# A change to a kernel

A Trainium2 kernel in raw Bass. Each change is traced through the code before it is run; then its result is given, and at the end why.

## The inputs

From the reference program:

~~~python
D_MODEL = 2048
BATCH = 1
SEQ = 512
DEPTH = 2
DEC_BATCH = 1
DEC_SEQ = 32
PAST_LEN = 256
CHUNK = 64
QBLOCK = 128
HEAD_DIM = 128
GROUP_W = D_MODEL // 4
H_FOX = GROUP_W // HEAD_DIM
H_BAND = GROUP_W // HEAD_DIM
H_SWA_Q = GROUP_W // HEAD_DIM
H_SWA_KV = H_SWA_Q // 2
H_MEM = 4
MEM_HD = GROUP_W // H_MEM
N_MEM = 256
BAND_PREV = 8
BAND_CTX = BAND_PREV * CHUNK
SWA_WINDOW = 128
SWA_PREV = SWA_WINDOW // CHUNK
REL_CLIP = 128
ROPE_THETA = 10000.0
LN_EPS = 1e-5
FORGET_BIAS_INIT = 3.0
NEG_INF = -1e30
ALPHA = (2 * DEPTH) ** 0.25
BETA = (8 * DEPTH) ** -0.25
FOX_W = H_FOX * HEAD_DIM
BAND_W = H_BAND * HEAD_DIM
SWA_Q_W = H_SWA_Q * HEAD_DIM
SWA_KV_W = H_SWA_KV * HEAD_DIM
MEM_W = H_MEM * MEM_HD
IN_SIZES = (FOX_W, FOX_W, FOX_W, H_FOX, BAND_W, BAND_W, BAND_W, SWA_Q_W, SWA_KV_W, SWA_KV_W, MEM_W, D_MODEL)
IN_TOTAL = sum(IN_SIZES)
kernel_name = 'hybrid_streaming_encoder_step'
~~~

The reference program's inputs, by name, type and shape:

~~~text
x_prompt: float32 [1, 512, 2048]
x_sample: float32 [1, 32, 2048]
cache_fox_k: float32 [2, 1, 256, 4, 128]
cache_fox_v: float32 [2, 1, 256, 4, 128]
cache_fox_logf: float32 [2, 1, 256, 4]
cache_band_k: float32 [2, 1, 256, 4, 128]
cache_band_v: float32 [2, 1, 256, 4, 128]
cache_swa_k: float32 [2, 1, 128, 2, 128]
cache_swa_v: float32 [2, 1, 128, 2, 128]
cache_mem_k: float32 [2, 1, 256, 4, 128]
cache_mem_v: float32 [2, 1, 256, 4, 128]
mem_prompt: float32 [1, 256, 2048]
ln_in_g: float32 [2048]
ln_in_b: float32 [2048]
w_in: float32 [2, 2048, 6660]
b_f: float32 [2, 4]
rel_bias: float32 [2, 4, 257]
sinks: float32 [2, 4]
w_mem_kv: float32 [2, 2048, 1024]
w_out: float32 [2, 2048, 2048]
ln_g: float32 [2, 2048]
ln_b: float32 [2, 2048]
~~~

## The kernel

This version passes the check below. Parts that the changes do not touch are left out, as marked.

~~~python
from contextlib import ExitStack
from itertools import count
import concourse.bass as bass
from concourse import mybir
ALU = mybir.AluOpType
ACT = mybir.ActivationFunctionType
F32 = mybir.dt.float32
F32R = mybir.dt.float32r
AX_X = mybir.AxisListType.X
P = 128
DM = 2048
KC = DM // P
SEQ, DEC, PAST = 512, 32, 256
TOK = SEQ + DEC
# ... lines 15 to 17 left out
HD = 128
GH = 4
HEADS = 4 * GH
ALPHA = (2 * DEPTH) ** 0.25
EPS = 1e-5
SCALE = HD ** -0.5
NEG = -1e30
RELW = SEQ + P
TILES = [(i * P, P) for i in range(SEQ // P)] + [(SEQ, DEC)]
# ... lines 27 to 41 left out
BLOCKS = ["s1", "s3", "a11", "d1", "a12", "d2", "s2", "s4", "a22"]
PRODUCTS = ["p1", "p2", "c11", "p5", "p7", "p6", "c22", "std12", "p3", "std21", "p4"]
BLOCKS_FIRST = ["a11", "a12", "d1", "d2", "s1", "s3", "s2", "s4", "a22"]
# ... lines 45 to 47 left out
V_UNITS = 2 * GH + PAIRS
K_LOADS = 2 * GH + PAIRS + GH
Q_SPLITS = 3 * GH
class Group:
    def __init__(self, blocks, cached, own, place, sink=False):
        self.blocks, self.cached, self.own, self.place, self.sink = blocks, cached, own, place, sink
        self.width = [P * len(b) for b in blocks] + [P * cached + own]
        self.at = [sum(w + 1 for w in self.width[:i]) for i in range(NT)]
        self.order = [i for _, _, i in place]
CAUSAL = [list(range(i + 1)) for i in range(4)]
FOX = Group(CAUSAL, 2, DEC, [(1, 0, 2), (1, 384, 0), (2, 0, 1), (0, 0, 3), (3, 0, 4)])
BAND = Group(CAUSAL, 2, DEC, [(1, 0, 2), (1, 384, 0), (2, 0, 1), (0, 0, 3), (3, 0, 4)])
SWA = Group([[0], [0, 1], [1, 2], [2, 3]], 1, DEC, [(0, 0, 1), (0, 256, 2), (1, 0, 3), (1, 256, 0), (2, 0, 4)], sink=True)
MEM = Group([[0, 1]] * 4, 2, 0, [(0, 0, 0), (0, 256, 1), (1, 0, 2), (1, 256, 3), (2, 0, 4)])
SW = sum(w + 1 for w in FOX.width)
PTW = 10 * P + 3 * DEC
# ... lines 64 to 76 left out
DVE_PLAN = [
    [("w1", 0), ("sum", 1), ("sum", 2), ("w", 0), ("sum", 3), ("sum", 4), ("w", 1), ("rstd", 0), ("norm", 0),
     ("w", 2), ("norm", 1), ("norm", 2), ("norm", 3), ("norm", 4), ("w", 3), ("sample", 0), ("x", 0), ("x", 1),
     ("w", 4), ("x", 2), ("mv", 4), ("x", 3), ("w", 5), ("x", 4), ("x", 5), ("mv", 5), ("x", 6), ("x", 7),
     ("low", 0), ("low", 1), ("low", 2), ("low", 3), ("low", 4), ("mv", 6), ("low", 5), ("low", 6), ("low", 7),
     ("blocks", 0), ("mv", 7), ("sums", 0), ("blocks", 1)],
    [("rstd", 0), ("norm", 0), ("w", 0), ("norm", 1), ("late", 0), ("w", 1), ("low", 0), ("norm", 2), ("norm", 3),
     ("w", 2), ("low", 1), ("norm", 4), ("low", 2), ("low", 3), ("w", 3), ("norm", 5), ("low", 4), ("w", 4),
     ("norm", 6), ("norm", 7), ("low", 5), ("w", 5), ("mv", 4), ("low", 6), ("low", 7), ("mv", 5),
     ("mv", 6), ("blocks", 0), ("mv", 7), ("sums", 0), ("blocks", 1)]]
# ... lines 87 to 116 left out
        self.eng, self.sem, self.base, self.k = eng, sem, 0, 0
# ... lines 118 to 127 left out
def encoder_step(nc, wt, wff, bff, x_t, mem_t, fox_k, fox_v, fox_logf, band_k, band_v, swa_k, swa_v, mem_k, mem_v,
                 rel_pad, sinks, ln_gt, ln_bt, ident_d, causal_d, swa_mask_d, cos_d, sin_d,
                 y_o, fk_o, fv_o, fl_o, bk_o, bv_o, sk_o, sv_o, mk_o, mv_o):
    with ExitStack() as ctx:
        top = [nc.sbuf_base]
        top[0] += -top[0] % 64
        def sb_at(name, shape, off, dt=F32):
            return nc.alloc_sbuf_tensor_at(name, shape, dt, offset=off)
        def sb(name, shape, dt=F32):
# ... lines 137 to 139 left out
            off = top[0]
            top[0] += size + -size % 64
            return sb_at(name, shape, off, dt)
        def sem(name):
            return ctx.enter_context(nc.semaphore(name))
        GB = ctx.enter_context(nc.psum_tensor("GB", [P, 4, 512], F32))
        AB = ctx.enter_context(nc.psum_tensor("AB", [P, 4, 512], F32))
        XH = sb("XH", [P, KC, TOK], F32R)
        XT = sb_at("XT", [P, NT - 1, DM], top[0])
        XL = sb("XL", [P, KC, TOK], F32R)
        TH = sb_at("TH", [P, 4, KS, HALF], top[0], F32R)
        TLOW = sb_at("TLOW", [P, KC, TOK], top[0], F32R)
# ... lines 152 to 155 left out
        lnb_at = top[0]
        XTS = sb_at("XTS", [P, DM], top[0])
        LNB = sb("LNB", [P, 5, TOK])
        ones = sb("ones", [P, P])
        arena = top[0]
        MTH = sb("MTH", [P, KC, NMEM], F32R)
        MTR = sb_at("MTR", [P, KC, NMEM], top[0])
        MTL = sb("MTL", [P, KC, NMEM], F32R)
        arena_end, top[0] = top[0], arena
        KT = sb("KT", [P, TOK])
        CT = sb_at("CT", [P, HALF], top[0])
        CU = sb_at("CU", [P, HALF], top[0] + 4 * HALF)
        QT = sb("QT", [P, TOK])
# ... lines 169 to 179 stand in the diff
        top[0] = arena_end
        MT = sb_at("MT", [P, 2, NMEM], top[0])
        MVN = sb_at("MVN", [P, 2, NMEM], top[0] + 8 * NMEM)
        AE = sb_at("AE", [P, 2, KS, P], top[0], F32R)
        XR = sb("XR", [P, 2, TOK])
        ident = sb("ident", [P, P])
        causal = sb("causal", [P, P])
        swam = sb("swam", [P, 2 * P])
        OS = sb_at("OS", [P, TOK], top[0])
        cos = sb("cos", [P, TOK])
        A3 = sb_at("A3", [P, KS, P], top[0])
        sin = sb("sin", [P, TOK])
        snk = sb("snk", [P, DEPTH * GH])
# ... lines 193 to 202 left out
        XST = sb("XST", [P, 6, NT])
        assert top[0] <= nc.sbuf_usable_end, (top[0], nc.sbuf_usable_end)
        SPL = sb_at("SPL", [P, 5, TOK], lnb_at, F32R)
# ... lines 206 to 208 left out
        RSTD, NMR, VE, SCR = LNB[:, 0, :], LNB[:, 1, :], LNB[:, 3, :], LNB[:, 4, :]
        NR = LNB[0:GH, 0:2, :].rearrange("p s c -> p (s c)")[:, 0:SEQ + PAST + DEC]
# ... lines 211 to 214 left out
        nc_rows = nc.dram_tensor("nc_rows", (GH, SEQ + PAST + DEC), F32, kind="Internal").ap()
# ... lines 216 to 286 left out
        pt = sem("pt")
        pte = sem("pte")
        vt = sem("vt")
        ve = sem("ve")
        vse = sem("vse")
        pv = sem("pv")
        oe = sem("oe")
        kh = sem("kh")
        k_low = sem("k_low")
        qh = sem("qh")
        eg = sem("eg")
        gd = sem("gd")
        oh = [sem("oh0"), sem("oh1")]
        ol = [sem("ol0"), sem("ol1")]
        zh = sem("zh")
        raw_a = [sem("raw_a0"), sem("raw_a1")]
        raw_d = [sem("raw_d0"), sem("raw_d1")]
        w_sum = sem("w_sum")
        b_hi = sem("b_hi")
        b_lo = sem("b_lo")
        b_pe = sem("b_pe")
# ... lines 308 to 313 stand in the diff
        q_low = sem("q_low")
        o_head = sem("o_head")
        ld_o = sem("ld_o")
        ld_rope = sem("ld_rope")
        egl = sem("egl")
        gdl = sem("gdl")
        c_dl = sem("c_dl")
        c_df = sem("c_df")
        c_da = sem("c_da")
        c_dc = sem("c_dc")
        c_al = sem("c_al")
        s_one = sem("s_one")
        block = ctx.enter_context(nc.Block())
        N_CONST = 6
# ... lines 328 to 337 left out
        def bank(p, name):
            if p % SW_PAIRS == 0 and name in ("c22", "p5", "p7", "p6"):
                return AB[:, ("p5", "p7", "p6", "c22").index(name), 0:HALF]
            at = {"p1": 0, "p6": 0, "p2": 1, "c11": 1, "c22": 1, "p5": 2, "std12": 2, "p3": 2}.get(name, 3)
            return GB[:, at, 0:HALF]
        slots = {"s1": 0, "s3": 1, "a11": 2, "s2": 2, "a12": 3, "s4": 3}
        def weight_block(name):
            if name == "a22":
                return AE[:, 0, :, :], AE[:, 1, :, :]
            if name in ("d1", "d2"):
                at = slice(0, 2 * KS) if name == "d1" else slice(2 * KS, KC)
                return WH[:, 1, at, :], WL[:, 1, at, :]
            at = slice(KS * slots[name], KS * (slots[name] + 1))
            return WH[:, 0, at, :], WL[:, 0, at, :]
        def weight_source(name):
            return {"a11": WR[:, 0, UPPER, :], "a12": WR[:, 0, LOWER, :], "a22": WR[:, 1, LOWER, :],
                    "d1": WR[:, 0, FULL, :], "d2": WR[:, 1, FULL, :], "s1": WR[:, 1, UPPER, :],
                    "s2": WR[:, 1, UPPER, :], "s3": A3[:, :, :], "s4": WR[:, 0, LOWER, :]}[name]
# ... lines 356 to 361 stand in the diff
            held, = own(eng, count)
            eng.wait_ge(s_one, 1)
            eng.wait_ge(sem, held)
        @block.sync
        def _(sp):
            sp.dma_start(WR[:, 0, :, :], wt[0]).then_inc(raw[0], 16)
            for p in range(NQ):
                cs = slice(p * KC // NQ, (p + 1) * KC // NQ)
                sp.dma_start(MTR[:, cs, :], mem_t[:, cs, :]).then_inc(ld_mem[p], 16)
            def load_rows(i):
                t0, r = TILES[i]
                sp.dma_start(token_rows(i), x_t[t0:t0 + r, :]).then_inc(s_x[i], 16)
            def load_first(n):
# ... lines 375 to 398 left out
            def load_pair(l, i):
# ... lines 400 to 407 left out
                for s, name in ((0, "d1"), (1, "d2")):
# ... lines 409 to 427 left out
        def _(pe):
            def gemm_half(n, s, hf, free):
# ... lines 430 to 432 left out
                for i, (w, x) in enumerate(((WH, XH), (WL, XH), (WH, XL))):
# ... lines 434 to 442 left out
            def out_tile(n, s, hf, free, split=None, middle=None):
# ... lines 444 to 447 left out
                for at, (i, k) in enumerate(order):
# ... lines 449 to 465 left out
            def scores(g, u, fl=None):
                if g is FOX:
                    pe.wait_ge(flr, fl)
                for j, (b, col, i) in enumerate(g.place):
# ... lines 470 to 473 left out
                    if i < 4:
                        ks = g.blocks[i][0] * P
                        parts.append((col, g.width[i], KH[:, ks:ks + g.width[i]], KL[:, ks:ks + g.width[i]]))
                    else:
                        w = P * g.cached
                        parts.append((col, w, KCH[:, 0:w], KCL[:, 0:w]))
                        if g.own:
                            parts.append((col + w, DEC, KH[:, SEQ:TOK], KL[:, SEQ:TOK]))
                    for at, w, k_hi, k_lo in parts:
                        for p, (q, k) in enumerate(((QH, k_hi), (QH, k_lo), (QL, k_hi))):
                            mm = pe.matmul(AB[0:r, b, at:at + w], q[:, t0:t0 + r], k, start=(p == 0), stop=(p == 2))
                    if j == len(g.place) - 1 or g.place[j + 1][0] != b:
                        mm.then_inc(sc[b], 1)
            def turn_probs(g, u):
# ... lines 488 to 493 stand in the diff
                    if j in (3, 7) or (j == len(blocks) - 1 and j < 7):
                        mm.then_inc(pt, 1)
                for b in range(g.cached):
                    mm = pe.transpose(AB[:, 2, 256 + DEC * b:256 + DEC * (b + 1)],
                                      S[0:DEC, g.at[4] + P * b:g.at[4] + P * (b + 1)], ident[0:DEC, 0:DEC])
                if g.own:
                    at = g.at[4] + P * g.cached
                    mm = pe.transpose(AB[0:DEC, 2, 320:320 + DEC], S[0:DEC, at:at + DEC], ident[0:DEC, 0:DEC])
                return mm
            def turn_v():
                mm = pe.transpose(AB[0:DEC, 2, 352:352 + P], VT[:, SEQ:TOK], ident[:, :])
                mm.then_inc(pt, 1)
# ... lines 506 to 512 stand in the diff
                    pe.wait_ge(ve, vu + 1)
# ... lines 514 to 525 stand in the diff
                                   start=(b == 0), stop=(b == g.cached - 1 and not g.own))
                if g.own:
                    mm = pe.matmul(AB[:, 2, 0:DEC], V[0:DEC, 4, :], PT[0:DEC, 10 * P + 2 * DEC:10 * P + 3 * DEC],
                                   start=False, stop=True)
                mm.then_inc(pv, 1)
            def product(out, weights, x_hi, x_lo, start=True, stop=True):
                hi_part, lo_part = weights
                chunks = x_hi.shape[1]
                for k in range(chunks):
                    for i, (w, x) in enumerate(((hi_part, x_hi), (lo_part, x_hi), (hi_part, x_lo))):
                        mm = pe.matmul(out, w[:, k, :], x[:, k, :], start=(start and k == 0 and i == 0),
                                       stop=(stop and k == chunks - 1 and i == 2))
                mm.then_inc(b_pe, 1)
            def two_tiles(l, p, after_p2=None, after_p3=None, after_std21=None):
# ... lines 540 to 547 left out
                def first_products():
                    pe.wait_ge(b_lo, made(p, "a11"))
                    if p:
                        pe.wait_ge(c_out, taken(p - 1, "u2"))
                    product(bank(p, "p1"), weight_block("a11"), *x_block(UPPER, 0))
                    pe.wait_ge(b_lo, made(p, "a12"))
                    if p:
                        pe.wait_ge(c_out, taken(p - 1, "c22"))
                    product(bank(p, "p2"), weight_block("a12"), *x_block(LOWER, 0), stop=False)
                    if after_p2 is not None:
                        after_p2()
                    pe.wait_ge(b_lo, made(p, "d1"))
                    product(bank(p, "c11"), weight_block("d1"), *x_block(FULL, 0), start=False)
# ... lines 561 to 567 left out
                if p % SW_PAIRS == 0:
# ... lines 569 to 571 left out
                    plain("std12", "d1", 1, False)
# ... lines 573 to 588 left out
                pe.wait_ge(c_copy, copied(p, "p5"))
                plain("std12", "d1", 1, False)
                last_of_upper()
                if after_p3 is not None:
                    after_p3()
                pe.wait_ge(c_out, taken(p, "v7"))
                plain("std21", "d2", 0, False)
                if after_std21 is not None:
                    after_std21()
                sum_product("p4", "a22", 3, start=False)
            def head(g, l, i, u, kl, vu):
                a, b = l * SW_PAIRS + 2 * i, l * SW_PAIRS + 2 * i + 1
                def all_scores():
                    pe.wait_ge(k_low, kl + 1)
# ... lines 603 to 615 stand in the diff
                gemm(n, m, 2, 0)
                pe.wait_ge(k_low, kl + 1)
                pe.wait_ge(zf[1], m + 1)
                scores(SWA, u)
                gemm(n, m, 2, 1)
                gemm(n, m, 3, 0)
                turn_probs(SWA, u)
                pe.wait_ge(zf[0], m + 2)
                turn_v()
                gemm(n, m, 3, 1)
                mix(SWA, u, kl, vu)
                gemm(n, m, 4, 0)
                pe.wait_ge(zf[1], m + 2)
# ... lines 629 to 631 left out
                turn_probs(SWA, u + 1).then_inc(pt, 1)
                gemm(n, m, 5, 1)
                mix(SWA, u + 1, kl, vu)
                pe.wait_ge(zf[0], m + 3)
                pe.wait_ge(k_low, kl + 2)
                scores(MEM, u + 2)
                gemm(n, m, 6)
                turn_probs(MEM, u + 2).then_inc(pt, 1)
                gemm(n, m, 7, 0)
                mix(MEM, u + 2, kl + 1, dm=dm)
                pe.wait_ge(zf[1], m + 3)
                pe.wait_ge(k_low, kl + 3)
# ... lines 644 to 646 left out
                turn_probs(MEM, u + 3).then_inc(pt, 1)
                gemm(n, m, 8, 1)
                mix(MEM, u + 3, kl + 2, dm=dm + 1)
# ... lines 650 to 653 left out
            def mean_of_first(cols, banks):
                for b, c in zip(banks, cols):
                    mm = pe.matmul(AB[:, b, 0:HALF], ones[:, :], OY[:, 0, c], start=True, stop=True)
                mm.then_inc(mu0, 1)
            def statistics(r, hs):
# ... lines 659 to 661 left out
                for i, total in enumerate((SUM1, SUM2)):
                    for h in hs:
                        mm = pe.matmul(AB[:, 2 * i + h, 0:HALF], ones[:, :], total[:, half(h)], start=True, stop=True)
                mm.then_inc(st, 1)
            def forget(l, hs, middle):
# ... lines 667 to 672 left out
                for h in hs:
                    for k in range(KC):
                        for i, w in enumerate((0, GH)):
                            mm = pe.matmul(AB[0:GH, h, 0:HALF], WFF[:, k, w:w + GH], XH[:, k, half(h)],
# ... lines 677 to 679 left out
                for k in range(KC):
                    pe.wait_ge(xl, NG * rnd + k // GC + 1)
                    for h in hs:
                        mm = pe.matmul(AB[0:GH, h, 0:HALF], WFF[:, k, 0:GH], XL[:, k, half(h)],
# ... lines 684 to 696 left out
            def turn_x(c):
                if c == 0:
                    pe.wait_ge(s_turn, 16 * N_TURN)
                    pe.wait_ge(x_norm, NT)
                    for k in range(KC):
                        mm = pe.transpose(AB[:, 3, DEC * k:DEC * (k + 1)], XTS[0:DEC, P * k:P * (k + 1)],
                                          ident[0:DEC, 0:DEC])
# ... lines 704 to 706 left out
                for i in range(NT - 1):
                    mm = pe.transpose(AB[:, c % 3, P * i:P * (i + 1)], XT[:, i, P * c:P * (c + 1)], ident[:, :])
                mm.then_inc(x_turn, 1)
            def mem_tile(l, j, turned, middle=None):
# ... lines 711 to 713 left out
                for i, (w, x) in enumerate(((WH, MTH), (WL, MTH), (WH, MTL))):
# ... lines 715 to 728 left out
            for l in range(DEPTH):
# ... lines 730 to 743 left out
                for gi, g in enumerate((FOX, BAND)):
# ... lines 745 to 766 left out
        @block.scalar
        def _(act):
            chain = Chain(act, c_al)
            def w_hi(n, s, m):
                act.wait_ge(raw[s], 16 * m)
                act.copy(WH[:, s, :, :], WR[:, s, :, :]).then_inc(hi, 1)
            def tile_done(n, m, j, ahead=True):
                act.wait_ge(zd, n + j + 2)
                if ahead:
                    w_hi(n + j + 2, j % 2, m + j // 2 + 1)
            def exps(g, u, kl=None):
                for j, i in enumerate(g.order):
                    act.wait_ge(mk, 5 * u + j + 1)
                    r, w = TILES[i][1], g.width[i] + g.sink
# ... lines 781 to 786 stand in the diff
            def take_o(u, c):
                act.wait_ge(pv, 2 * u + 3)
                act.copy(OY[:, c, 0:SEQ], AB[:, 3, :]).then_inc(oe, 1)
                act.wait_ge(pv, 2 * u + 4)
                act.copy(OY[:, c, SEQ:TOK], AB[:, 2, 0:DEC]).then_inc(oe, 1)
            def gate_exp(s, u):
                act.wait_ge(gd, u + 1)
                act.activation(split2(ES[:, :]), z2(s), ACT.Tanh, scale=0.5).then_inc(eg, 1)
            def last_gate_exp(h):
                act.activation(ES[:, half(h)], GB[:, 2 + h, 0:HALF], ACT.Tanh, scale=0.5).then_inc(egl, 1)
            def o_hi(c, h):
                act.copy(XH[:, c, half(h)], OY[:, c, half(h)]).then_inc(oh[h], 1)
            def take_v_tile(vu):
                act.wait_ge(o_v, 16 * (vu + 1))
                act.copy(split2(VT[:, :]), z2(0)).then_inc(zf[0], 1)
            def k_hi(kl, w, cached):
                act.copy(KH[:, 0:w], KT[:, 0:w])
                act.wait_ge(ld_kc, 16 * (kl + 1))
                act.copy(KCH[:, 0:P * cached], KTC[:, 0:P * cached]).then_inc(kh, 1)
            def block_hi(p, name):
                freed = {"s1": (p - 1, "p5"), "s3": (p - 1, "p7"), "a11": (p - 1, "p6"), "d1": (p - 1, "std12"),
                         "a12": (p - 1, "p3"), "d2": (p - 1, "std21"), "a22": (p - 1, "p4"), "s2": (p, "p1"),
                         "s4": (p, "p2")}[name]
                if freed[0] >= 0:
                    act.wait_ge(b_pe, ran(*freed))
                if name in ("s1", "s2", "s3", "s4"):
                    act.wait_ge(w_sum, 4 * p + ("s3", "s1", "s2", "s4").index(name) + 1)
                elif name in ("d1", "d2"):
                    act.wait_ge(raw_d[name == "d2"], 16 * (p + 1))
                else:
                    act.wait_ge(raw_a[name == "a22"], 16 * (p + 1))
                act.copy(weight_block(name)[0], weight_source(name)).then_inc(b_hi, 1)
            def copy_product(p, name):
# ... lines 820 to 824 left out
                act.copy(dst[:, :], bank(p, name)).then_inc(c_copy, 1)
            def first_blocks(l):
                p, n = l * SW_PAIRS, l * LT + MEM_TILES
                act.wait_ge(zd, n)
                block_hi(p, "a11")
                block_hi(p, "a12")
                act.wait_ge(zd, n + 1)
                for name in ("d1", "d2", "s1", "s3"):
                    block_hi(p, name)
            def x_sum_hi(l, i):
                act.wait_ge(x_sums, 4 * l + i + 1)
                source, hi_part, _ = x_piece(i)
                act.copy(hi_part, source).then_inc(x_thi, 1)
            def take_head(i, u, l):
# ... lines 839 to 841 left out
                act.copy(OS[:, 0:SEQ], AB[:, 3, :]).then_inc(oe, 1)
                act.wait_ge(pv, 2 * u + 4)
                act.copy(OS[:, SEQ:TOK], AB[:, 2, 0:DEC]).then_inc(oe, 1)
            def head(g, l, i, u, vu, kl):
                a, b, last = l * SW_PAIRS + 2 * i, l * SW_PAIRS + 2 * i + 1, i == 2 * GH - 1
                copy_product(a, "p1")
                block_hi(a, "s2")
                block_hi(a, "s4")
# ... lines 850 to 853 left out
                block_hi(a, "a22")
                copy_product(a, "p5")
                block_hi(b, "s1")
                block_hi(b, "s3")
                for name in ("a11", "d1", "a12"):
                    block_hi(b, name)
                act.wait_ge(c_out, taken(a, "c12"))
                if g is FOX:
                    act.wait_ge(o_fl, 16 * (l + 1))
                    act.wait_ge(o_rows, 16 * (l + 1))
                act.copy(KH, KT[:, :])
                act.wait_ge(ld_kc, 16 * (kl + 1))
                act.copy(KCH, KTC[:, :]).then_inc(kh, 1)
                block_hi(b, "d2")
                act.wait_ge(c_out, taken(a, "c21"))
                act.mul(QH, GA[:, :], SCALE).then_inc(qh, 1)
                copy_product(b, "p1")
                block_hi(b, "s2")
                block_hi(b, "s4")
                block_hi(b, "a22")
                exps(g, u)
                copy_product(b, "p5")
                if not last:
# ... lines 877 to 889 stand in the diff
            def pair(n, m, u, vu, kl, dm, j, l):
                if j == 0:
                    act.wait_ge(b_pe, ran((l + 1) * SW_PAIRS - 1, "p4"))
                w_hi(n + 1, 1, m)
                tile_done(n, m, 0)
                act.wait_ge(zf[0], m + 1)
                k_hi(kl, TOK, SWA.cached)
                tile_done(n, m, 1)
                exps(SWA, u)
                tile_done(n, m, 2)
                take_v_tile(vu)
                take_v(vu)
                tile_done(n, m, 3)
# ... lines 903 to 906 left out
                act.wait_ge(ld_km, 16 * (dm + 1))
                k_hi(kl + 1, NMEM, MEM.cached)
# ... lines 909 to 913 left out
                act.wait_ge(ld_km, 16 * (dm + 2))
                k_hi(kl + 2, NMEM, MEM.cached)
# ... lines 916 to 945 left out
            def mem_hi(r):
                for p in range(NQ):
                    cs = slice(p * KC // NQ, (p + 1) * KC // NQ)
                    act.wait_ge(ld_mem[p], 16 * (r + 1))
                    act.copy(MTH[:, cs, :], MTR[:, cs, :]).then_inc(m_hi, 1)
            def take_shift(rnd, banks, cols):
                act.wait_ge(mu0, rnd + 1)
                act.mul(SHIFT[:, cols], AB[:, banks[0], 0:HALF], KC).then_inc(sh, 1)
# ... lines 954 to 957 left out
            def seed(r, h):
                rnd, cols = sums(r, h), half(h)
                act.wait_ge(st, rnd + 1)
                act.activation(SCR[:, cols], AB[:, h, 0:HALF], ACT.Square).then_inc(m2, 1)
# ... lines 962 to 964 left out
            def x_chunk(r, h, c, split=True):
# ... lines 966 to 971 left out
                if split:
                    act.copy(XH[:, c, cols], OY[:, c, cols]).then_inc(xh, 1)
# ... lines 974 to 976 left out
            def gate_weights(l):
                act.copy(WFF[:, :, 0:GH], WFR[:, l * KC:(l + 1) * KC, :]).then_inc(ffh, 1)
            def mem_done(l, j):
# ... lines 980 to 988 left out
                act.copy(MT[:, s, :], GB[:, 2 * s, 0:NMEM]).then_inc(zf[s], 1)
# ... lines 990 to 1007 left out
            def first_sample():
                act.wait_ge(x_smp, 1)
                act.copy(XH[:, :, SEQ:TOK], OY[:, :, SEQ:TOK]).then_inc(x_smph, 1)
            def first_hi(g):
                for c in range(g * GC, (g + 1) * GC):
                    act.wait_ge(nx, c + 1)
                    act.copy(XH[:, c, 0:SEQ], OY[:, c, 0:SEQ]).then_inc(xh, 1)
# ... lines 1015 to 1020 left out
            for l in range(DEPTH):
# ... lines 1022 to 1055 left out
                for gi, g in enumerate((FOX, BAND)):
# ... lines 1057 to 1108 left out
        def _(dve):
            chain = Chain(dve, c_da)
            def w_lo(n, s):
                dve.wait_ge(hi, n + 1)
                dve.tensor_tensor(WL[:, s, :, :], WR[:, s, :, :], WH[:, s, :, :].bitcast(F32),
                                  ALU.subtract).then_inc(lo, 1)
            def soft_in(g, u, l=None, j=None, k=0, after={}):
                if g is FOX:
                    dve.wait_ge(bdr, 2 * (l * GH + j + 1))
                if g is BAND:
                    dve.wait_ge(bmr, l * GH + j + 1)
                for place, (b, col, i) in enumerate(g.place):
                    t0, r = TILES[i]
                    w, at = g.width[i], g.at[i]
                    dve.wait_ge(sc[b], (l * 2 * GH + (GH if g is BAND else 0) + j if b == 3 else u) + 1)
                    src, dst = AB[0:r, b, col:col + w], S[0:r, at:at + w]
                    def add(c0, c1, bias, ):
                        chain.step(dve.tensor_tensor(dst[:, c0:c1], src[:, c0:c1], bias, ALU.add))
                    if g is FOX:
# ... lines 1128 to 1134 left out
                    elif g is BAND:
# ... lines 1136 to 1145 left out
                        chain.step(dve.tensor_copy(dst, src))
                    if g.sink:
                        at_s = l * GH + j * 2 + k
                        chain.step(dve.tensor_copy(S[0:r, at + w:at + w + 1], snk[0:r, bass.ds(at_s, 1)]))
                    chain.wait()
                    dve.tensor_reduce(nmx[0:r, i:i + 1], S[0:r, at:at + w + g.sink], AX_X, ALU.max,
                                      negate=True).then_inc(mk, 1)
                    if place in after:
                        after[place]()
            def soft_out(g, u):
                dve.wait_ge(ex, 5 * u + 5)
                chain.link(dve.reciprocal(rsum[:, 0:NT], esum[:, 0:NT]))
                for i in g.order:
# ... lines 1159 to 1164 stand in the diff
                    dve.wait_ge(pt, 3 * u + b + 1)
                    w = P * min(4, n - 4 * b)
                    dve.tensor_copy(PT[:, 512 * b:512 * b + w], AB[:, b, 0:w]).then_inc(pte, 1)
                dve.wait_ge(pt, 3 * u + 3)
                if n > 8:
                    dve.tensor_copy(PT[:, 8 * P:n * P], AB[:, 2, 0:(n - 8) * P])
                ins = dve.tensor_copy(PT[:, 10 * P:10 * P + DEC * g.cached], AB[:, 2, 256:256 + DEC * g.cached])
                if g.own:
                    ins = dve.tensor_copy(PT[0:DEC, 10 * P + 2 * DEC:PTW], AB[0:DEC, 2, 320:320 + DEC])
                ins.then_inc(pte, 1)
                if vu is not None:
                    dve.tensor_copy(V[0:DEC, 4, :], AB[0:DEC, 2, 352:352 + P]).then_inc(vse, 1)
            def gate(s, u, c, zf_n):
# ... lines 1178 to 1184 left out
            def rope(s, dst, sw, k_before=None):
                h = HD // 2
                chain.step(dve.tensor_copy(split2(sw[0:h, :]), z2(s)[h:HD]))
                chain.step(dve.tensor_copy(split2(sw[h:HD, :]), z2(s)[0:h]))
# ... lines 1189 to 1196 left out
                else:
                    chain.link(add)
                    chain.link(dve.tensor_copy(QH, dst[:, :]))
                    dve.tensor_tensor(QL, dst[:, :], QH.bitcast(F32), ALU.subtract).then_inc(zf[s], 1)
            def k_lo(kl, w, cached):
                dve.wait_ge(kh, kl + 1)
                dve.tensor_tensor(KL[:, 0:w], KT[:, 0:w], KH[:, 0:w].bitcast(F32), ALU.subtract)
                dve.tensor_tensor(KCL[:, 0:P * cached], KTC[:, 0:P * cached], KCH[:, 0:P * cached].bitcast(F32),
                                  ALU.subtract).then_inc(k_low, 1)
            def q_lo(s, qn):
                dve.wait_ge(qh, qn + 1)
                dve.scalar_tensor_tensor(split2(QL), z2(s), SCALE, split2(QH.bitcast(F32)), ALU.mult, ALU.subtract) \
                    .then_inc(zf[s], 1)
            def weight_sum(p, name):
                a11, a12 = weight_source("a11"), weight_source("a12")
                a21, a22 = weight_source("s1"), weight_source("a22")
                if name == "s3":
                    for s in range(2):
                        dve.wait_ge(raw_a[s], 16 * (p + 1))
                    ins = dve.tensor_tensor(A3[:, :, :], a11, a21, ALU.subtract)
                elif name == "s1":
                    ins = dve.tensor_tensor(a21, a21, a22, ALU.add)
                elif name == "s2":
                    dve.wait_ge(b_hi, made(p, "s1"))
                    ins = dve.tensor_tensor(a21, a21, a11, ALU.subtract)
                else:
                    dve.wait_ge(w_sum, 4 * p + 3)
                    dve.wait_ge(b_hi, made(p, "a12"))
                    ins = dve.tensor_tensor(a12, a12, a21, ALU.subtract)
                ins.then_inc(w_sum, 1)
            def block_lo(p, name):
                hi_part, lo_part = weight_block(name)
                dve.wait_ge(b_hi, made(p, name))
                dve.tensor_tensor(lo_part, weight_source(name), hi_part.bitcast(F32), ALU.subtract).then_inc(b_lo, 1)
# ... lines 1231 to 1264 left out
            def x_sum_low(l, i):
# ... lines 1266 to 1268 left out
                dve.tensor_tensor(lo_part, source, hi_part.bitcast(F32), ALU.subtract).then_inc(x_tlo, 1)
# ... lines 1270 to 1274 left out
            def head(g, l, i, u, vu, kl):
# ... lines 1276 to 1281 left out
                dve.wait_ge(o_k, 16 * (vu + 1))
# ... lines 1283 to 1291 left out
                block_lo(b, "a11")
                take_product(a, "c22", GA[:, half(1)])
                block_lo(b, "d1")
                take_product(a, "c12", KT[:, half(1)])
                block_lo(b, "a12")
                k_lo(kl, TOK, g.cached)
                take_product(a, "c21", GA[:, half(0)])
                dve.wait_ge(qh, l * Q_SPLITS + i + 1)
                dve.scalar_tensor_tensor(QL, GA[:, :], SCALE, QH.bitcast(F32), ALU.mult, ALU.subtract) \
                    .then_inc(q_low, 1)
                second_blocks(b)
                def first_values():
                    dve.wait_ge(o_v, 16 * (vu + 1))
                    take_product(b, "c11", VT[:, half(0)])
                soft_in(g, u, l, i % GH, after={1: first_values})
                take_product(b, "u2")
                dve.wait_ge(q_low, l * 2 * GH + i + 1)
                take_product(b, "v7", GA[:, half(0)])
                take_product(b, "w", GA[:, half(1)])
                if not last:
                    weight_sum(b + 1, "s3")
                    weight_sum(b + 1, "s1")
                soft_out(g, u)
                take_product(b, "c22", GA[:, half(1)])
                if not last:
                    for name in ("s1", "s3", "a11", "d1"):
                        block_lo(b + 1, name)
                take_product(b, "c12", VT[:, half(1)])
                if last:
# ... lines 1321 to 1327 stand in the diff
                at = half(h)
                dve.wait_ge(egl, 2 * l + h + 1)
                ga = dve.scalar_tensor_tensor(GA[:, at], ES[:, at], 1.0, GB[:, 2 + h, 0:HALF], ALU.add, ALU.mult)
                if h == 0:
                    ga.then_inc(zf[1], 1)
                    dve.wait_ge(zf[1], zf_n)
                    dve.wait_ge(oe, 2 * HEADS * (l + 1) + 2)
                else:
                    chain.link(ga)
                out = dve.scalar_tensor_tensor(OY[:, KC - 1, at], OY[:, KC - 1, at], 0.5, GA[:, at], ALU.mult,
                                               ALU.mult)
                out.then_inc(gdl, 1)
                if h == 1:
                    dve.wait_ge(gdl, 2 * l + 2)
                    dve.sem_inc(gd, 1)
                    dve.sem_inc(eg, 1)
            def o_lo(c, h, l):
                dve.wait_ge(oh[h], c + (l * KC + 1))
                dve.tensor_tensor(XL[:, c, half(h)], OY[:, c, half(h)], XH[:, c, half(h)].bitcast(F32),
                                  ALU.subtract).then_inc(ol[h], 1)
            def pair(n, m, u, vu, kl, l, j):
# ... lines 1349 to 1352 left out
                rope(0, KT, GA, vu)
                w_lo(n + 2, 0)
                k_lo(kl, TOK, SWA.cached)
# ... lines 1356 to 1361 left out
                take_probs(SWA, u, vu)
# ... lines 1363 to 1369 left out
                k_lo(kl + 1, NMEM, MEM.cached)
                take_probs(SWA, u + 1)
# ... lines 1372 to 1375 left out
                k_lo(kl + 2, NMEM, MEM.cached)
                take_probs(MEM, u + 2)
# ... lines 1378 to 1383 left out
                take_probs(MEM, u + 3)
# ... lines 1385 to 1395 left out
            def mem_lo(r):
                for p in range(NQ):
                    cs = slice(p * KC // NQ, (p + 1) * KC // NQ)
                    dve.wait_ge(m_hi, NQ * r + p + 1)
                    dve.tensor_tensor(MTL[:, cs, :], MTR[:, cs, :], MTH[:, cs, :].bitcast(F32), ALU.subtract) \
                        .then_inc(m_lo, 1)
            def centre(c, cols):
                dve.tensor_tensor(OY[:, c, cols], OY[:, c, cols], SHIFT[:, cols], ALU.subtract).then_inc(cen, 1)
# ... lines 1404 to 1411 left out
            def rstd(r, h):
                rnd, cols = sums(r, h), half(h)
                mean, mean_sq = AB[:, h, 0:HALF], AB[:, 2 + h, 0:HALF]
                ve, scr, nmr, inv = VE[:, cols], SCR[:, cols], NMR[:, cols], RSTD[:, cols]
                dve.wait_ge(m2, rnd + 1)
                dve.scalar_tensor_tensor(ve, mean_sq, EPS, scr, ALU.add, ALU.subtract).then_inc(vr, 1)
# ... lines 1418 to 1432 left out
            def x_lo(r, h, g):
                rnd, cols, cs = rounds(r, h), half(h) if r else slice(0, SEQ), slice(g * GC, (g + 1) * GC)
                dve.wait_ge(xh, rnd * KC + (g + 1) * GC)
                dve.tensor_tensor(XL[:, cs, cols], OY[:, cs, cols], XH[:, cs, cols].bitcast(F32), ALU.subtract) \
                    .then_inc(xl, 1)
            def gate_weights_low(l):
                dve.wait_ge(ffh, l + 1)
                dve.tensor_tensor(WFF[:, :, GH:2 * GH], WFR[:, l * KC:(l + 1) * KC, :], WFF[:, :, 0:GH].bitcast(F32),
                                  ALU.subtract).then_inc(ffl, 1)
# ... lines 1442 to 1454 left out
            def first_rstd():
                ve, inv, t = XST[:, 3, :], XST[:, 4, :], XST[:, 5, :]
                dve.wait_ge(x_sq, NT)
                dve.tensor_scalar(ve, XST[:, 2, :], 1.0 / DM, EPS, ALU.mult, ALU.add).then_inc(x_ve, 1)
                dve.wait_ge(x_sd, 1)
                chain.link(dve.scalar_tensor_tensor(t, inv, -0.5, ve, ALU.mult, ALU.mult))
# ... lines 1461 to 1466 left out
            def first_sample():
                def every_token(t):
                    return t[:, 0:KC].unsqueeze(2).broadcast_to([P, KC, DEC])
                dve.wait_ge(x_turn, 1)
                x = OY[:, :, SEQ:TOK]
                chain.link(dve.tensor_tensor(x, AB[:, 3, :].rearrange("p (c t) -> p c t", c=KC), every_token(gT),
                                             ALU.mult))
                dve.tensor_tensor(x, x, every_token(bT), ALU.add).then_inc(x_smp, 1)
            def first_affine(g):
                for c in range(g * GC, (g + 1) * GC):
                    dve.wait_ge(x_turn, c + 2)
                    dve.tensor_scalar(OY[:, c, 0:SEQ], AB[:, c % 3, :], gT[:, c:c + 1], bT[:, c:c + 1], ALU.mult,
                                      ALU.add).then_inc(nx, 1)
            def first_sample_low():
                dve.wait_ge(x_smph, 1)
                dve.tensor_tensor(XL[:, :, SEQ:TOK], OY[:, :, SEQ:TOK], XH[:, :, SEQ:TOK].bitcast(F32), ALU.subtract)
# ... lines 1483 to 1494 left out
            for l in range(DEPTH):
                chain = chains["ln" if l else "first"]
                for kind, i in DVE_PLAN[l]:
# ... lines 1498 to 1515 left out
                    elif kind == "low":
# ... lines 1517 to 1520 left out
                    elif kind == "blocks":
                        for name in (("a11", "a12", "d1"), ("d2",))[i]:
# ... lines 1523 to 1536 left out
                chain.link(dve.tensor_scalar(split2(LF), AB[0:GH, 0:2, 0:HALF], bf, None, ALU.add))
# ... lines 1538 to 1546 left out
                dve.scalar_tensor_tensor(LF, LF, 0.0, T1, ALU.min, ALU.subtract).then_inc(flr, 1)
                dve.wait_ge(flr, l + 1)
                unit = one[0:GH, 0:1]
                chain.step(dve.tensor_tensor_scan(NR[:, 0:SEQ], unit.broadcast_to([GH, SEQ]), LF[:, 0:SEQ], 0.0,
                                                  ALU.mult, ALU.subtract))
                chain.link(dve.tensor_tensor_scan(NR[:, SEQ:SEQ + PAST], unit.broadcast_to([GH, PAST]),
                                                  CL[:, l * PAST:(l + 1) * PAST], 0.0, ALU.mult, ALU.subtract))
                dve.tensor_tensor_scan(NR[:, SEQ + PAST:], unit.broadcast_to([GH, DEC]), LF[:, SEQ:TOK],
                                       NR[:, SEQ + PAST - 1:SEQ + PAST], ALU.mult, ALU.subtract).then_inc(ncr, 1)
# ... lines 1556 to 1558 left out
                for gi, g in enumerate((FOX, BAND)):
# ... lines 1560 to 1616 left out
        def _(pool):
            def token_sums(l):
# ... lines 1619 to 1621 left out
                pool.tensor_tensor(t1, t3, t1, ALU.subtract).then_inc(x_sums, 1)
                pool.wait_ge(x_sums, 4 * l + 1)
                pool.tensor_tensor(t3, t2, t3, ALU.subtract).then_inc(x_sums, 1)
                pool.wait_ge(x_sums, 4 * l + 2)
                pool.tensor_tensor(t2, t2, t1, ALU.subtract).then_inc(x_sums, 1)
                pool.wait_ge(x_sums, 4 * l + 3)
                pool.tensor_tensor(t4, t4, t2, ALU.subtract).then_inc(x_sums, 1)
            for i, done in enumerate((o_k, o_v, o_mv[0], o_mv[1])):
                pool.dma_start(rsum[i:i + 1, NT:NT + 1], ident_d[0:1, 0:1]).then_inc(done, 16)
            for l in range(DEPTH):
# ... lines 1632 to 1648 left out
                for gi, g in enumerate((FOX, BAND)):
                    for h in range(GH):
                        u, vu = l * HEADS + GH * gi + h, l * V_UNITS + GH * gi + h
                        a, b = l * SW_PAIRS + 2 * (GH * gi + h), l * SW_PAIRS + 2 * (GH * gi + h) + 1
                        pool.wait_ge(pv, 2 * u + 2)
                        kc, vc = (fox_k, fox_v) if g is FOX else (band_k, band_v)
                        ko, vo = (fk_o, fv_o) if g is FOX else (bk_o, bv_o)
                        pool.dma_start(KTC[:, :], kc[l, h]).then_inc(ld_kc, 16)
                        if g is BAND:
                            pool.wait_ge(s_toep, 16 * DEPTH)
                        if g is FOX:
# ... lines 1660 to 1664 left out
                        if g is FOX:
# ... lines 1666 to 1669 left out
                            pool.tensor_tensor(BD[0:DEC, SEQ:TOK], BI[0:DEC, SEQ + PAST:], causal[0:DEC, 0:DEC],
# ... lines 1671 to 1678 left out
                        upper_part(a, KT[:, half(1)], o_k, 16 * (vu + 1))
                        pool.wait_ge(c_out, taken(a, "c12"))
                        pool.dma_start(ko[l, h], KT[:, :]).then_inc(o_k, 16)
                        upper_part(b, VT[:, half(1)], o_v, 16 * (vu + 1))
# ... lines 1683 to 1694 left out
                with pool.Fori(0, PAIRS) as j:
                    nc.cur_bb.disable_value_cache()
                    u, vu, dm = l * HEADS + 2 * GH + j * 4, l * V_UNITS + 2 * GH + j, l * GH + 2 * j
# ... lines 1698 to 1702 left out
                    pool.dma_start(sk_o[l, j], KT[:, TOK - P - DEC:TOK]).then_inc(o_k, 16)
                    wait_apart(pool, zf[0], m + 2)
                    pool.dma_start(sv_o[l, j], VT[:, TOK - P - DEC:TOK]).then_inc(o_v, 16)
                    for k in range(2):
                        pool.wait_ge(sc[2], u + k + 2)
                        wait_apart(pool, o_k, 16 * (vu + 2))
# ... lines 1709 to 1711 left out
                        pool.dma_start(V[:, 0:2, :], mv_o[l, j * 2 + k]).then_inc(ld_vm, 16)
# ... lines 1713 to 1720 left out
_OUTS = [(KC, P, TOK), ((DEPTH, GH, P, TOK)), ((DEPTH, GH, P, TOK)), ((DEPTH, GH, TOK)),
         ((DEPTH, GH, P, TOK)), ((DEPTH, GH, P, TOK)), ((DEPTH, PAIRS, P, P + DEC)), ((DEPTH, PAIRS, P, P + DEC)),
         ((DEPTH, GH, P, NMEM)), ((DEPTH, GH, P, 2, HD))]
def kernel(**inputs):
# ... lines 1725 to 1739 left out
    for l in range(DEPTH):
        wi, wm, wo = a["w_in"][l], a["w_mem_kv"][l], a["w_out"][l]
        t = [cols(wm, P * j) for j in range(MEM_TILES)]
        for g, (k0, q0, v0) in enumerate(((fk, fq, fv), (bk, bq, bv))):
# ... lines 1744 to 1760 left out
    pos = np.concatenate([np.arange(SEQ), PAST + np.arange(DEC)]).astype(f32)
    half = HD // 2
# ... lines 1763 to 1770 left out
    arrays = {
# ... lines 1772 to 1779 left out
        "swa_k": keys(a["cache_swa_k"]), "swa_v": values(a["cache_swa_v"]).reshape(DEPTH, PAIRS, P, HD),
# ... lines 1781 to 1793 left out
    for i, shape in enumerate(_OUTS):
# ... lines 1795 to 1802 left out
    mem_v = np.ascontiguousarray(mv_.transpose(0, 3, 2, 1, 4).reshape(DEPTH, NMEM, GH, HD)[:, None])
    y = np.ascontiguousarray(y.reshape(DM, TOK).T)
    return (y[None, :SEQ], y[None, SEQ:],
# ... lines 1806 to 1811 left out
            heads(sk_, P, P + DEC), heads(sv_, P, P + DEC))
~~~

## The check

Each version is built for the chip and then run in the instruction-level simulator with its race detector on. The run must end, and the outputs must be finite and agree with the reference within bounds. A version can fail by a data race, a semaphore race, a deadlock, NaN or inf, wrong values, a read of memory that it has not written, or a refusal by the build. The simulator fills memory that was never written with NaN and refuses most reads of bytes that still belong to an earlier tile.

## Change 1, to the kernel above

~~~diff
--- before.py
+++ after.py
@@ -169,11 +169,15 @@
         VT = sb("VT", [P, TOK])
         ES = sb("ES", [P, TOK])
         GA = sb("GA", [P, TOK])
+        VH = sb_at("VH", [P, 4, HD], top[0], F32R)
         V = sb("V", [P, NT, HD])
+        PTL = sb_at("PTL", [P, 10 * P], top[0], F32R)
         S = sb("S", [P, SW])
+        PTH = sb_at("PTH", [P, 10 * P], top[0], F32R)
         PT = sb("PT", [P, PTW])
         KTC = sb("KTC", [P, PAST])
         VC = sb("VC", [P, 2, HD])
+        VL = sb_at("VL", [P, 4, HD], top[0], F32R)
         BI = sb("BI", [P, SEQ + PAST + DEC])
         BD = sb("BD", [P, TOK])
         assert top[0] <= arena_end, (top[0], arena_end)
@@ -308,6 +312,9 @@
         c_copy = sem("c_copy")
         c_part = sem("c_part")
         c_out = sem("c_out")
+        p_turned = sem("p_turned")
+        p_high = sem("p_high")
+        v_low = sem("v_low")
         x_sums = sem("x_sums")
         x_thi = sem("x_thi")
         x_tlo = sem("x_tlo")
@@ -356,6 +363,8 @@
         def x_piece(i):
             rows, h = ((UPPER, 0), (UPPER, 1), (LOWER, 1), (LOWER, 0))[i]
             return OY[:, rows, half(h)], TH[:, i, :, :], TLOW[:, rows, half(h)]
+        key_order = [(i, 0) for i in range(4)] + [(i, 1) for i in range(1, 4)] + [(3, 3), (2, 2), (3, 2)]
+        key_cols = [(0, 0, 4), (1, 4, 3), (2, 8, 2), (3, 7, 1)]
         def pt_col(j):
             return PT[:, P * j:P * (j + 1)]
         def wait_apart(eng, sem, count):
@@ -488,6 +497,8 @@
                 pe.wait_ge(pr, 5 * u + 5)
                 j = 0
                 blocks = [(i, b) for i in range(4) for b in range(len(g.blocks[i]))]
+                if g in (FOX, BAND):
+                    blocks = key_order
                 for j, (i, b) in enumerate(blocks):
                     at = g.at[i] + P * b
                     mm = pe.transpose(AB[:, j // 4, P * (j % 4):P * (j % 4 + 1)], S[:, at:at + P], ident[:, :])
@@ -506,7 +517,7 @@
                 for i in range(4):
                     mm = pe.transpose(AB[:, 3, P * i:P * (i + 1)], VT[:, P * i:P * (i + 1)], ident[:, :])
                 mm.then_inc(vt, 1)
-            def mix(g, u, kl, vu=None, dm=None):
+            def mix(g, u, kl, vu=None, dm=None, vu_low=None):
                 pe.wait_ge(pte, 3 * u + 3)
                 pe.wait_ge(ld_vc, 16 * (kl + 1))
                 if vu is not None:
@@ -514,12 +525,19 @@
                     pe.wait_ge(vse, vu + 1)
                 if dm is not None:
                     pe.wait_ge(ld_vm, 16 * (dm + 1))
-                j = 0
-                for i in range(4):
-                    for b, kb in enumerate(g.blocks[i]):
-                        mm = pe.matmul(AB[:, 3, P * i:P * (i + 1)], V[:, kb, :], pt_col(j),
-                                       start=(b == 0), stop=(b == len(g.blocks[i]) - 1))
-                        j += 1
+                if g in (FOX, BAND):
+                    pe.wait_ge(v_low, vu_low + 1)
+                    for p, (v, t) in enumerate(((VH, PTH), (VL, PTH), (VH, PTL))):
+                        for kb, j, n in reversed(key_cols) if p == 2 else key_cols:
+                            mm = pe.matmul(AB[:, 3, P * kb:], v[:, kb, :], t[:, P * j:P * (j + n)],
+                                           start=(p == 0 and kb == 0), stop=(p == 2 and kb == 0))
+                else:
+                    j = 0
+                    for i in range(4):
+                        for b, kb in enumerate(g.blocks[i]):
+                            mm = pe.matmul(AB[:, 3, P * i:P * (i + 1)], V[:, kb, :], pt_col(j),
+                                           start=(b == 0), stop=(b == len(g.blocks[i]) - 1))
+                            j += 1
                 mm.then_inc(pv, 1)
                 for b in range(g.cached):
                     mm = pe.matmul(AB[:, 2, 0:DEC], VC[:, b, :], PT[:, 10 * P + DEC * b:10 * P + DEC * (b + 1)],
@@ -603,13 +621,13 @@
                     pe.wait_ge(q_low, l * 2 * GH + i + 1)
                     scores(g, u, fl=l + 1)
                 def all_probs():
-                    turn_probs(g, u)
+                    turn_probs(g, u).then_inc(p_turned, 1)
                 def all_values():
                     pe.wait_ge(c_out, taken(b, "c12"))
                     turn_v()
                 two_tiles(l, a)
                 two_tiles(l, b, all_scores, all_probs, all_values)
-                mix(g, u, kl, vu)
+                mix(g, u, kl, vu, vu_low=l * 2 * GH + i)
             def pair(n, m, u, kl, vu, dm, last):
                 gemm(n, m, 0)
                 gemm(n, m, 1)
@@ -781,6 +799,17 @@
                     s = S[0:r, g.at[i]:g.at[i] + w]
                     act.activation(s, s, ACT.Exp, bias=nmx[0:r, i:i + 1],
                                    accum_out=esum[0:r, i:i + 1]).then_inc(ex, 1)
+            def probs_hi(u, i):
+                for b in range(3):
+                    if b < 2:
+                        act.wait_ge(pt, 3 * u + b + 1)
+                    else:
+                        act.wait_ge(p_turned, i + 1)
+                    w = P * (4 if b < 2 else 2)
+                    act.copy(PTH[:, 512 * b:512 * b + w], AB[:, b, 0:w]).then_inc(p_high, 1)
+            def take_v_hi(vu):
+                act.wait_ge(vt, vu + 1)
+                act.copy(VH[:, :, :], AB[:, 3, :].rearrange("p (b d) -> p b d", b=4)).then_inc(ve, 1)
             def take_v(vu):
                 act.wait_ge(vt, vu + 1)
                 act.copy(V[:, 0:4, :], AB[:, 3, :].rearrange("p (b d) -> p b d", b=4)).then_inc(ve, 1)
@@ -877,13 +906,16 @@
                     block_hi(b + 1, "s1")
                     block_hi(b + 1, "s3")
                 if last:
+                    probs_hi(u, l * 2 * GH + i)
                     act.wait_ge(b_pe, ran(b, "p3"))
                     w_hi(l * LT + C0, 0, l * (LT // 2) + C0 // 2 + 1)
                 else:
-                    for name in ("a11", "d1", "a12"):
+                    for name in ("a11", "d1"):
                         block_hi(b + 1, name)
+                    probs_hi(u, l * 2 * GH + i)
+                    block_hi(b + 1, "a12")
                     block_hi(b + 1, "d2")
-                take_v(vu)
+                take_v_hi(vu)
                 act.wait_ge(c_out, taken(b, "c21"))
                 act.activation(ES[:, :], GA[:, :], ACT.Tanh, scale=0.5).then_inc(eg, 1)
                 take_head(i, u, l)
@@ -1159,6 +1191,22 @@
                     r, w = TILES[i][1], g.width[i]
                     s = S[0:r, g.at[i]:g.at[i] + w]
                     dve.tensor_scalar(s, s, rsum[0:r, i:i + 1], None, ALU.mult).then_inc(pr, 1)
+            def probs_lo(u, i, vu):
+                dve.wait_ge(p_turned, i + 1)
+                for b in range(3):
+                    w = P * (4 if b < 2 else 2)
+                    dve.wait_ge(p_high, 3 * i + b + 1)
+                    low = dve.tensor_tensor(PTL[:, 512 * b:512 * b + w], AB[:, b, 0:w],
+                                            PTH[:, 512 * b:512 * b + w].bitcast(F32), ALU.subtract)
+                    if b < 2:
+                        low.then_inc(pte, 1)
+                dve.tensor_copy(PT[:, 10 * P:10 * P + 2 * DEC], AB[:, 2, 256:256 + 2 * DEC])
+                dve.tensor_copy(PT[0:DEC, 10 * P + 2 * DEC:PTW], AB[0:DEC, 2, 320:320 + DEC]).then_inc(pte, 1)
+                dve.wait_ge(pt, 3 * u + 3)
+                dve.tensor_copy(V[0:DEC, 4, :], AB[0:DEC, 2, 352:352 + P]).then_inc(vse, 1)
+                dve.wait_ge(ve, vu + 1)
+                dve.tensor_tensor(VL[:, :, :], AB[:, 3, :].rearrange("p (b d) -> p b d", b=4), VH[:, :, :].bitcast(F32), ALU.subtract) \
+                    .then_inc(v_low, 1)
             def take_probs(g, u, vu=None):
                 n = sum(len(b) for b in g.blocks)
                 for b in range(2):
@@ -1321,7 +1369,7 @@
                     w_lo(l * LT + C0, 0)
                 else:
                     block_lo(b + 1, "a12")
-                take_probs(g, u, vu)
+                probs_lo(u, l * 2 * GH + i, vu)
                 take_product(b, "c21", GA[:, half(0)])
                 head_gate(i, l, u, b)
             def last_gate(h, l, zf_n):
~~~

### Trace

1. Hunks in order.
   - Allocation: VH over V, PTL over S, PTH over PT, VL at the start of BI.
   - Semaphores: p_turned, p_high, v_low.
   - Tables: key_order, key_cols.
   - turn_probs: new block order for FOX and BAND, banks AB 0 to 2.
   - mix: a three-pass split into AB bank 3, with a v_low wait.
   - PE head: p_turned on the last probability transpose, and vu_low.
   - ACT: probs_hi and take_v_hi added and placed in head; a12 moves after probs_hi.
   - DVE: probs_lo added, replacing take_probs in head.

2. Overlays, in floats. FOX widths are 128, 256, 384, 512 and 288, so `at` is 0, 129, 386, 771, 1284 and SW is 1573. PTL covers S[0:1280], short of the sample rows at 1284. PTH covers PT[0:1280], and the sample columns start at 1280. VH takes 512 of V's 640 floats and leaves V[:, 4, :] alone. VL takes 512 of BI's 800. No arena space is added.

3. Does the column table match? key_order gives j=0..3 as queries 0..3 with key 0, and j=4..6 as queries 1..3 with key 1. Then j=7 is (3,3), j=8 is (2,2) and j=9 is (3,2). key_cols reads key 1 at j 4, three blocks, into columns 128:512. Key 2 is read at j 8, two blocks, into 256:512, and key 3 at j 7, one block, into 384:512. Every product lands on its own query. The layout is right.

4. Accumulation in bank 3. The first matmul is p=0, kb=0 with `start` over all 512 columns. Everything later has start False and adds. In p=2 the order is reversed, so the last is kb=0 with stop, again over 512 columns. One group spans one bank, as the Trainium skill's PSUM page requires. All operands are F32R on both sides and are written as F32R. The sum is VH·PTH + VL·PTH + VH·PTL, so the values hold.

5. Counts. In turn_probs, pt rises at j=3 and j=7; j=9 gives none, and turn_v gives the third. The returned sample transpose carries no earlier increment, so p_turned sits on it alone. probs_lo gives pte two increments in the loop and one after, three per head, as take_probs did. p_high gets three per head, and probs_lo waits 3i+b+1, with i = l*8+i. For head 0 that is 1, 2, 3; for head 9, 28 to 30; for head 15, 46 to 48. v_low is one per head, against vu_low+1. All agree.

6. Is PTL written while S is still being transposed? `dve.wait_ge(p_turned, i + 1)` comes first, and p_turned is on the last S transpose. PE matmuls finish in program order, so S is free. The next head's soft_in overwrites PTL only after sc, which PE raises after the previous mix. Closed.

7. VL over BI: the bias is read by soft_in on DVE before soft_out, and the VL write follows through further semaphores. Pool refills for the next head after `pool.wait_ge(pv, 2 * u + 2)`, which counts the previous mix. The exact BI loads are left out. The printed wait precedes the part of the loop where they would stand, so nothing printed breaks this.

8. VH and PTH: ACT writes PTH after pt or p_turned. The previous mix precedes those transposes on PE. take_v_hi follows vt in the same way. The VL subtraction reads bank 3 after ve, so ACT has left it, and PE rewrites bank 3 only after v_low. Closed.

9. Can it deadlock? ACT order is b+1's s1, s3, a11, d1, then probs_hi, a12, d2, then take_v_hi. DVE order is soft_out, c22, lows of s1, s3, a11, d1, then c12, the low of a12, then probs_lo. probs_hi needs p_turned, which needs pr from soft_out, already passed. DVE's a12 needs ACT past probs_hi, which needs no later DVE work. PE's turn_v needs c12, which DVE takes before a12. mix needs pte, vse and v_low, all reachable. The last head has the same shape. No cycle.

10. Bank order in AB 0 and 1. ACT reads bank 0 after pt 3u+1 while PE is on bank 1. DVE reads bank b after ACT's p_high for it. PE next writes banks 0 and 1 in later scores, after mix has waited pte 3u+3. Clean.

11. Bank 2: what orders turn_v against its new readers? turn_v writes `AB[0:DEC, 2, 352:352 + P]` in partitions 0 to 31 of bank 2. Its printed gate is `pe.wait_ge(c_out, taken(b, "c12"))`. The old reader of bank 2 waited `pt, 3 * u + 3`, the increment on that very transpose, so it came after it. The new ACT read of AB[:, 2, 0:256] waits only p_turned, raised before std21 and turn_v. No PE wait on p_high appears between.

12. Does the c12 wait close it indirectly? DVE takes c12 before the low of a12, so c12 does not depend on the ACT reads in probs_hi. ACT's bank 2 copy may therefore run while PE performs the sample V transpose. Only std21 separates them in time.

13. The DVE side is the same. After c_out for c12, probs_lo reads bank 2 three times (the low part, the cached sample columns, the own sample columns) before `dve.wait_ge(pt, 3 * u + 3)`. For a non-last head DVE first waits for a12 from ACT and subtracts two whole banks. That delays its bank 2 reads to about the time PE ends std21 and enters turn_v. Nothing fixes who is first.

14. Are disjoint columns enough? The Trainium skill's PSUM page says a TensorE write and a ScalarE or VectorE access to one bank and quadrant collide even at disjoint columns, and that guarding must be by bank and quadrant. Partitions 0 to 31 are shared here. The finding stands: an unordered same-bank access, twice per head.

15. Weighing: layout, sums, counts, overlays and deadlock all hold. The one fault is bank 2 in every FOX and BAND head, with ACT's read against turn_v first and DVE's reads second. No printed edge orders it, though std21 may separate the two in time and the bytes are disjoint, so a checker that looks only at bytes would miss it. The forecast is a PSUM bank conflict reported as a data race.

Verdict before the run: it fails with a data race (chance of passing: 38 in 100).

### Result

The version failed with a data race.

~~~text
PsumBankConflict: PSUM bank conflict (core 0): PE WRITE(AB) and the earlier Activation READ(AB) both use PSUM bank 6, partitions 0-31, and nothing orders them: the earlier instruction is Activation instruction #101 and engine PE is only synchronized with Activation instructions through #98.
Prior Instruction I-15360 : ACT TensorCopy wait:S[p_turned]>=1 out=[dt.float32r@PTH_75_set+1024:[[1280, 128], [1, 256]]] in=[dt.float32@AB_set+1024:[[2048, 128], [1, 256]]]  update:S[p_high]++1
Current Instruction I-1753 :  PE Matmult wait:S[c_out]>=13 out=[dt.float32@AB_set+1376:[[2048, 32], [1, 128]]] in=[dt.float32@ident_86_set:[[128, 128], [1, 128]], dt.float32@VT_68_set+512:[[544, 128], [1, 32]]] start_tensor_calc=True stop_tensor_calc=True is_transpose=True tile_size=(128, 32) tile_position=(0, 0)  update:S[pt]++1
~~~

## Trying a fix

Steps 11 to 13 found it: AB's third bank is the message's bank 6, the `p_high` copy its Activation #101, the `pt` transpose its PE write. This repair makes `turn_v` follow ACT's read and DVE's reads follow `turn_v`, without waiting on DVE's later work.

~~~diff
--- before.py
+++ after.py
@@ -625,4 +625,5 @@
                 def all_values():
                     pe.wait_ge(c_out, taken(b, "c12"))
+                    pe.wait_ge(p_high, 3 * (l * 2 * GH + i) + 3)
                     turn_v()
                 two_tiles(l, a)
@@ -1197,4 +1198,6 @@
                     w = P * (4 if b < 2 else 2)
                     dve.wait_ge(p_high, 3 * i + b + 1)
+                    if b == 2:
+                        dve.wait_ge(pt, 3 * u + 3)
                     low = dve.tensor_tensor(PTL[:, 512 * b:512 * b + w], AB[:, b, 0:w],
                                             PTH[:, 512 * b:512 * b + w].bitcast(F32), ALU.subtract)
@@ -1203,5 +1206,4 @@
                 dve.tensor_copy(PT[:, 10 * P:10 * P + 2 * DEC], AB[:, 2, 256:256 + 2 * DEC])
                 dve.tensor_copy(PT[0:DEC, 10 * P + 2 * DEC:PTW], AB[0:DEC, 2, 320:320 + DEC]).then_inc(pte, 1)
-                dve.wait_ge(pt, 3 * u + 3)
                 dve.tensor_copy(V[0:DEC, 4, :], AB[0:DEC, 2, 352:352 + P]).then_inc(vse, 1)
                 dve.wait_ge(ve, vu + 1)
~~~

PE now starts `turn_v` after the third `p_high` of the head, and DVE touches bank 2 only after that transpose's `pt`, so both pairs are ordered. `probs_hi` needs only `p_turned` and work that c12 already implies, so no cycle appears; counts and space stay unchanged. The remaining risk is a second fault behind this one, most likely VL over BI against left-out loads. A pass is more likely than not. Chance of passing: 82 in 100.

The patched version passed the check.

The run confirms that the patch cures the conflict; the patched version was not run on a chip. The message named no DVE access, and no run tried the moved `pt` wait alone, so the run does not show whether it was needed. That no cycle appears rests partly on left-out lines, among them the body of `take_product` and the counts `taken` and `made`; the run ended, so no deadlock arose in it. "Only after" holds within `probs_lo`; `soft_in` reads bank 2 earlier, after `sc`. The sample V transpose can no longer overlap ACT's bank 2 copy.

## Why change 1 failed

The rule, from the message and the Trainium skill's PSUM page: two engines touching one PSUM bank in the same 32-partition quadrant need an order, even on disjoint columns.

Before the change ACT did not read bank 2 for probabilities, and `take_probs` read it only after `pt, 3 * u + 3`, raised in these heads by the sample V transpose itself.

On a chip the skill page reports PSUM_COLLISION and wrong reads when such accesses overlap; whether they overlap here is not run.

The trace in hindsight. The trace's forecast was right. Step 11 decided it, with step 14 supplying the bank-and-quadrant rule. Step 12 is false in "Only std21 separates them in time": `pe.wait_ge(c_out, taken(b, "c12"))` also stands between them, after std21. Its claim that c12 does not depend on ACT's copy rested on the left-out body of `take_product`; the message bears it out. Step 7 rested on left-out BI loads, and the patched version's pass gives no sign of a fault there. The DVE reads of step 13 are a second access that no printed line orders against `turn_v`, though the message does not name them; the patched version places them after it through `pt`.

To carry over. When a change adds or moves an access to a PSUM bank, check that it and every other engine's access to that bank and quadrant are ordered, in either direction, even where the columns are disjoint.
